# A change to a kernel

A Trainium2 kernel in raw Bass. Each change is traced through the code before it is run; then its result is given, and at the end why.

## The inputs

From the reference program:

~~~python
D_MODEL = 2048
BATCH = 1
SEQ = 256
DEPTH = 2
HEAD_DIM = 128
N_HEADS = D_MODEL // HEAD_DIM
BLOCK = 128
GRID_W = 64
ROW_WIN = 8
COL_WIN = 16
A_HEADS = N_HEADS // 2
B_HEADS = N_HEADS // 2
DIFF_QK_DIM = HEAD_DIM // 2
LAMBDA_INIT = 0.2
C_HEADS = N_HEADS // 2
C_PATTERNS = ((128, 1), (512, 4), (2048, 16))
C_GROUPS = len(C_PATTERNS)
D_HEADS = N_HEADS // 2
D_KV_HEADS = D_HEADS // 4
D_HALF_WINDOW = 128
ROPE_THETA = 500000.0
ROPE_FRACTION = 4
RMS_EPS = 1e-6
NEG_INF = -1e30
EVEN_IN_WIDTHS = (
    A_HEADS * HEAD_DIM, A_HEADS * HEAD_DIM, A_HEADS * HEAD_DIM, A_HEADS * HEAD_DIM,
    B_HEADS * 2 * DIFF_QK_DIM, B_HEADS * 2 * DIFF_QK_DIM, B_HEADS * HEAD_DIM, B_HEADS * HEAD_DIM,
)
EVEN_OUT = A_HEADS * HEAD_DIM + B_HEADS * HEAD_DIM
ODD_OUT = C_HEADS * HEAD_DIM + D_HEADS * HEAD_DIM
kernel_name = "hybrid_natten_diff_dilated_swa_encoder"
_drawn_inputs = setup_inputs
def setup_inputs(seed: int = 0) -> dict:
    key = jax.random.key(seed)
    ks = jax.random.split(key, 16)
    d = D_MODEL
    def nrm(k, shape, scale):
        return jax.random.normal(k, shape, jnp.float32) * scale
    even_in = sum(EVEN_IN_WIDTHS)
    odd_in = sum(ODD_IN_WIDTHS)
    return {
        "x": nrm(ks[0], (BATCH, SEQ, D_MODEL), 1.0),
        "l0_pre_g": 1.0 + nrm(ks[1], (d,), 0.05),
        "l0_w_in": nrm(ks[2], (d, even_in), d ** -0.5),
        "l0_rpb": nrm(ks[3], (A_HEADS, 2 * ROW_WIN - 1, 2 * COL_WIN - 1), 0.5),
        "l0_lam_q1": nrm(ks[4], (DIFF_QK_DIM,), 0.1),
        "l0_lam_k1": nrm(ks[5], (DIFF_QK_DIM,), 0.1),
        "l0_lam_q2": nrm(ks[6], (DIFF_QK_DIM,), 0.1),
        "l0_lam_k2": nrm(ks[7], (DIFF_QK_DIM,), 0.1),
        "l0_subln_g": 1.0 + nrm(ks[8], (HEAD_DIM,), 0.05),
        "l0_w_out": nrm(ks[9], (EVEN_OUT, d), EVEN_OUT ** -0.5),
        "l0_post_g": 1.0 + nrm(ks[10], (d,), 0.05),
        "l1_pre_g": 1.0 + nrm(ks[11], (d,), 0.05),
        "l1_w_in": nrm(ks[12], (d, odd_in), d ** -0.5),
        "l1_sink": nrm(ks[13], (D_HEADS,), 1.0),
        "l1_w_out": nrm(ks[14], (ODD_OUT, d), ODD_OUT ** -0.5),
        "l1_post_g": 1.0 + nrm(ks[15], (d,), 0.05),
    }
def setup_inputs(seed=0):
    import zlib
    import numpy as np
    out = dict(_drawn_inputs(seed))
    spreads = {}
    factors = {'l1_sink': 8.0}
    for name, (base, spread) in spreads.items():
        noise = np.random.default_rng([zlib.crc32(name.encode()), seed]).standard_normal(out[name].shape)
        drawn = base * np.exp(spread * noise) if base else spread * noise
        out[name] = jnp.asarray(drawn.astype(out[name].dtype))
    for name, factor in factors.items():
        out[name] = (out[name] * factor).astype(out[name].dtype)
    return out
~~~

## The kernel

This version passes the check below. Parts that the changes do not touch are left out, as marked.

~~~python
from contextlib import ExitStack
import math
import numpy as np
import concourse.bass as bass
from concourse import mybir
ALU = mybir.AluOpType
ACT = mybir.ActivationFunctionType
AX_X = mybir.AxisListType.X
F32 = mybir.dt.float32
F32R = mybir.dt.float32r
P = 128
SEQ = 256
D_MODEL = 2048
NT = SEQ // P
KT = D_MODEL // P
NB = 512
CK = 4
CHUNKS = KT // CK
HEAD = 128
UH = NB // HEAD
BODY = 3 * CHUNKS
RAW = 4
SPLIT = 3
NEG = -1.0e30
EPS = 1e-6
OUT_BLOCKS = D_MODEL // NB
GRID_W = 64
ROWS = SEQ // GRID_W
RPB_R, RPB_C = 15, 31
SCALE = HEAD ** -0.5
SCALE_B = (HEAD // 2) ** -0.5
LAMBDA_INIT = 0.2
BODIES = (5, 8)
LAYER_CHUNKS = [n * BODY + CHUNKS + OUT_BLOCKS * CHUNKS for n in BODIES]
CHUNK0 = (0, LAYER_CHUNKS[0])
ALL_CHUNKS = sum(LAYER_CHUNKS)
OUT_ORDER = ([(0, c) for c in range(3)] + [(1, c) for c in range(3)] + [(0, 3), (1, 3)]
             + [(2, c) for c in range(4)] + [(3, c) for c in range(4)])
OUT_SET = (1, 2, 0, 1)
GATE_SLOTS = (0, 1, 2, 4)
TURN_SLOTS = (1, 2, 3, 5)
OUT_SLOTS = tuple(CHUNKS + OUT_ORDER.index((n, 3)) + 1 for n in range(OUT_BLOCKS))
PROJ0 = (0, 3 * BODIES[0] + 1)
CONST_COLS = {}
_at = 0
for _name, _n in (("ident", P), ("mask_a", SEQ), ("mask_w", NT * SEQ), ("mask_g1", P), ("mask_g2", P),
                  ("mask_d", NT * SEQ), ("cos0", 256), ("sin0", 256), ("cos1", 256), ("sin1", 256)):
    CONST_COLS[_name] = (_at, _n)
    _at += _n
CONST_N = _at
class Unit:
    def __init__(self, kind, layer, body, index, step=0, mask=None):
        self.kind, self.layer, self.mask = kind, layer, mask
        self.step = step
        self.body = body + step
        self.index = index + step
        self.heads = 8 if kind == "D" else UH
    def head(self, j):
        return 4 * self.index + j
    def plain(self, j):
        return self.head(j) - (2 * UH if self.layer else 0)
    def diff(self, j):
        return self.head(j) - 2 * UH
    def at(self, j):
        return 5 + 2 * j if self.kind == "D" else 6 + 4 * j
    def stages(self, h, *offsets):
        return [j for j in range(self.heads) if h - self.at(j) in offsets]
ATTENTION = [
    ("A", 0, 1, 0, 2, None), ("B", 0, 3, 2, 2, None),
    ("W", 1, 1, 4, 2, "mask_w"), ("G", 1, 3, 6, 2, "mask_g1"), ("G", 1, 5, 8, 2, "mask_g2"),
    ("D", 1, 7, 10, 1, "mask_d"),
]
def build(nc, weights, x_nat, x_perm, consts, pre_g, post_g, rpb, lam, subln, sink, out):
    with ExitStack() as ctx:
        def sb(name, shape, dt=F32):
            return ctx.enter_context(nc.sbuf_tensor(name, shape, dt))
        def sem(name):
            return ctx.enter_context(nc.semaphore(name))
        raw = sb("raw", [P, RAW, CK * NB])
        w_hi = sb("w_hi", [P, SPLIT, CK * NB], F32R)
        w_lo = sb("w_lo", [P, SPLIT, CK * NB], F32R)
        act_hi = sb("act_hi", [P, KT, SEQ], F32R)
        act_lo = sb("act_lo", [P, KT, SEQ], F32R)
        unit = sb("unit", [P, 3, NT, NB])
        mix = sb("mix", [P, NT, D_MODEL])
        resid = sb("resid", [P, NT, D_MODEL])
        qT = sb("qT", [P, UH * SEQ])
        kT = sb("kT", [P, UH * SEQ])
        scores = sb("scores", [P, 2, NT * SEQ])
        probs = sb("probs", [P, 2, NT * SEQ])
        pT = sb("pT", [P, 2 * SEQ])
# ... lines 92 to 135 left out
        acc = [[ctx.enter_context(nc.psum_tensor(f"acc{s}_{t}", [P, NB], F32)) for t in range(NT)]
               for s in range(3)]
        bank = [ctx.enter_context(nc.psum_tensor(f"bank_{n}", [P, NB], F32)) for n in ("x", "y")]
        X, Y = bank
        names = ("consts_in x_in bias_in vecs_in resid_in postg_in out_sent "
                 "hi_ready lo_ready chunk_used proj_ready roped rope_a "
                 "turn_full turn_hi turn_taken qk_full qk_ready "
                 "s_full masked maxed negm_ready probs_ready sink_ready "
                 "map0_full map1_full map0_max map1_max map0_neg map1_neg map0_exp map1_exp b_inv b_w b_scaled "
                 "pt_full pt_ready o_full o_squared o_taken unit_done "
                 "m_new m_diff m_exp m_wsum m_rsum m_old m_scaled "
                 "pre_sq pre_sum pre_var pre_std pre_rdy lam_p lam_s lam_e lam_rdy bias_rdy negsink_rdy "
                 "y_sq y_scaled y_part y_sum y_var y_std y_rdy x_new "
                 "rs_v rs_s rs_rdy tanh_done gate_u gate_done").split()
        S = {n: sem(n) for n in names}
        landed = [sem(f"landed{i}") for i in range(RAW)]
        def const(name):
            a, n = CONST_COLS[name]
            return cst[:, a:a + n]
        ident = const("ident")
        def loops(eng, layer):
            yield None, 0, 0
            for kind, lay, body, index, count, mask in ATTENTION:
                if lay != layer:
                    continue
                if count == 1:
                    yield Unit(kind, lay, body, index, 0, mask), body, 0
                else:
                    with eng.Fori(0, count) as i:
                        yield Unit(kind, lay, body, index, i, mask), body, i
        block = ctx.enter_context(nc.Block())
        @block.sync
        def _(sp):
            for g in range(RAW):
                sp.dma_start(raw[:, g, :], weights[g]).then_inc(landed[g], 16)
            with sp.Fori(1, ALL_CHUNKS // RAW) as n:
                src = [sp.snap(n * RAW + r) for r in range(RAW)]
                free = [sp.snap(n * RAW + r - RAW + 1) for r in range(RAW)]
                for r in range(RAW):
                    sp.wait_ge(S["lo_ready"], free[r])
                    sp.dma_start(raw[:, r, :], weights[bass.ds(src[r], 1)].rearrange("a p n -> p (a n)")).then_inc(
                        landed[r], 16)
            for n in range(OUT_BLOCKS):
                cols = slice(n * NB, (n + 1) * NB)
                sp.wait_ge(S["x_new"], NT * (OUT_BLOCKS + n + 1))
                sp.dma_start(out[:, cols].rearrange("(t p) n -> p t n", p=P), resid[:, :, cols]).then_inc(S["out_sent"], 16)
            sp.wait_ge(S["out_sent"], 16 * OUT_BLOCKS)
        @block.gpsimd
        def _(pool):
            for t in range(NT):
                pool.dma_start(resid[:, t, :], x_nat[t * P:(t + 1) * P, :]).then_inc(S["x_in"], 16)
            pool.dma_start(cst[:, :], consts).then_inc(S["consts_in"], 16)
            pool.dma_start(preg[:, :, :], pre_g).then_inc(S["vecs_in"], 16)
            pool.dma_start(lamv[:, :, :].rearrange("p a b -> p (a b)"), lam.partition_broadcast(P)).then_inc(S["vecs_in"], 16)
            for t in range(NT):
                pool.dma_start(subg[:, t, :], subln.partition_broadcast(P)).then_inc(S["vecs_in"], 16)
            pool.dma_start(sinkb[:, :], sink.partition_broadcast(P)).then_inc(S["vecs_in"], 16)
            for t in range(NT):
                for half in range(2):
                    r = 2 * t + half
                    for h in range(8):
                        src = bass.AP(rpb.tensor, h * RPB_R * RPB_C + (7 - r) * RPB_C + 15 - (GRID_W - 1),
                                      [[1, GRID_W], [RPB_C, ROWS], [1, GRID_W]])
                        at = (h * NT + t) * SEQ
                        pool.dma_start(bias_in[half * 64:half * 64 + 64, at:at + SEQ].rearrange(
                            "p (j k) -> p j k", j=ROWS), src).then_inc(S["bias_in"], 16)
            pool.dma_start(postg[:, :], post_g[0].partition_broadcast(P)).then_inc(S["postg_in"], 16)
            def rotate(u, k, blk, cols, group):
                width = group // 4
                n_groups = NT * cols // group
                if cols == NB:
                    v = unit[:, blk, :, :].rearrange("p t (g c) -> p (t g) c", c=group)
                    view = lambda a: a.rearrange("p (g c) -> p g c", c=width)
                else:
                    v = unit[:, blk, :, 0:cols].rearrange("p t (g c) -> p t g c", c=group)
                    view = lambda a: a.rearrange("p (t g c) -> p t g c", t=NT, c=width)
                n = n_groups * width
                cos, sin = const(f"cos{u.layer}"), const(f"sin{u.layer}")
                if cols != NB:
                    sl = lambda a: a.rearrange("p (t g c) -> p t g c", t=NT, c=width)[:, :, 0:cols // group, :]
                    cos, sin = sl(cos), sl(sin)
                else:
                    cos, sin = view(cos), view(sin)
                rc, rs = view(rope_c[:, 0:n]), view(rope_s[:, 0:n])
                h = width // 2
                idx = (slice(None),) * (2 if cols == NB else 3)
                first, second, whole = idx + (slice(0, h),), idx + (slice(h, width),), idx + (slice(0, width),)
                count = 2 * (u.index - 2) + k
                pool.tensor_tensor(rc, v[whole], cos, ALU.mult).then_inc(S["rope_a"], 1)
                pool.tensor_tensor(rs[first], v[second], sin[first], ALU.mult).then_inc(S["rope_a"], 1)
                pool.tensor_tensor(rs[second], v[first], sin[second], ALU.mult).then_inc(S["rope_a"], 1)
                pool.wait_ge(S["rope_a"], 3 * count + 3)
                pool.tensor_tensor(v[whole], rc, rs, ALU.add).then_inc(S["roped"], 1)
            pool.wait_ge(S["consts_in"], 16)
            for layer in range(2):
                for u, _, _ in loops(pool, layer):
                    if u is None or u.kind == "A":
                        continue
                    turns = ((0, NB), (1, NB), (2, 2 * HEAD)) if u.kind == "D" else ((0, NB), (1, NB))
                    for k, (blk, cols) in enumerate(turns):
                        pool.wait_ge(S["proj_ready"], PROJ0[layer] + 3 * u.body - 2 + k)
                        pool.wait_ge(S["roped"], 2 * (u.index - 2) + k)
                        rotate(u, k, blk, cols, HEAD // 2 if layer == 0 else HEAD)
                if layer == 0:
                    pool.wait_ge(S["masked"], 2 * UH)
                    for t in range(NT):
                        pool.dma_start(resid[:, t, :], x_perm[t * P:(t + 1) * P, :]).then_inc(S["resid_in"], 16)
                    pool.wait_ge(S["y_scaled"], OUT_BLOCKS)
                    pool.dma_start(postg[:, :], post_g[1].partition_broadcast(P)).then_inc(S["postg_in"], 16)
        @block.tensor
        def _(pe):
            def half_chunk(g, buf, half, tiles, first):
                if half == 0:
                    pe.wait_ge(S["lo_ready"], g + 1)
                for kk in (2 * half, 2 * half + 1):
                    kt = first + kk
                    for t in range(NT):
                        sl = slice(t * P, (t + 1) * P)
                        cols = slice(kk * NB, (kk + 1) * NB)
                        for n, (a, w) in enumerate(((act_hi, w_hi), (act_hi, w_lo), (act_lo, w_hi))):
                            m = nc.tensor.matmul(tiles[t][:, :], a[:, kt, sl], w[:, buf, cols],
                                                 start=(kt == 0 and n == 0), stop=(kt == KT - 1 and n == 2))
                if half == 1:
                    m.then_inc(S["chunk_used"], 1)
            def turn(f, srcs):
                if f >= 2:
                    pe.wait_ge(S["turn_taken"], f - 1)
                for n, src in enumerate(srcs):
                    m = nc.tensor.transpose(bank[f % 2][:, n * P:(n + 1) * P], src, ident)
                m.then_inc(S["turn_full"], 1)
            def turn_x(layer, k):
                if layer == 1:
                    if k % 2 == 0:
                        pe.wait_ge(S["x_new"], 2 * (k // 2 + 1))
                turn(16 * layer + k, [resid[:, t, kt * P:(kt + 1) * P] for kt in (2 * k, 2 * k + 1) for t in range(NT)])
            def turn_mix(layer, c, f):
                if f == 0:
                    pe.wait_ge(S["gate_done"], 4 * layer + c + 1)
                k = 2 * c + f
                turn(16 * layer + 8 + k,
                     [mix[:, t, kt * P:(kt + 1) * P] for kt in (2 * k, 2 * k + 1) for t in range(NT)])
            def qk_fills(u, fills):
                for f in fills:
                    if u.kind == "D":
                        blk, h0 = ((0, 0), (0, 2), (1, 0), (1, 2), (2, 0))[f]
                        need = (1, 1, 2, 2, 3)[f]
                    else:
                        blk, h0 = ((0, 0), (0, 2), (1, 0), (1, 2))[f]
                        need = (1, 1, 2, 2)[f]
                    if f == 0:
                        pe.wait_ge(S["turn_taken"], 16 * u.layer + 8)
                        pe.wait_ge(S["o_taken"], u.head(0))
                    if f >= 2:
                        pe.wait_ge(S["qk_ready"], 4 * u.index + f - 1)
                    if u.kind == "A":
                        pe.wait_ge(S["proj_ready"], PROJ0[0] + 3 * (u.body - 1) + need)
                    else:
                        pe.wait_ge(S["roped"], 2 * (u.index - 2) + need)
                    for n, (h, t) in enumerate(((h0, 0), (h0, 1), (h0 + 1, 0), (h0 + 1, 1))):
                        m = nc.tensor.transpose(bank[f % 2][:, n * P:(n + 1) * P],
                                                unit[:, blk, t, h * HEAD:(h + 1) * HEAD], ident)
                    m.then_inc(S["qk_full"], 1)
            def score(u, j):
                q = qT[:, :] if j < UH else unit_out_flat
                jq, jk = j % UH, (j // UH if u.kind == "D" else j)
                pe.wait_ge(S["qk_ready"], 4 * u.index + (5 if u.kind == "D" else 4))
                if j > 0:
                    pe.wait_ge(S["masked"], u.plain(j))
                for t in range(NT):
                    lhs = q[:, jq * SEQ + t * P:jq * SEQ + (t + 1) * P]
# ... lines 306 to 312 left out
            def score_map(u, j, c):
                if c == 0:
                    pe.wait_ge(S["qk_ready"], 4 * u.index + 4)
                    if j > 0:
                        pe.wait_ge(S["map0_exp"], u.diff(j))
                else:
                    if j > 0:
                        pe.wait_ge(S["o_taken"], u.head(j))
                rows = slice(64 * c, 64 * c + 64)
                for t in range(NT):
# ... lines 323 to 326 left out
            def turn_probs(u, j):
                p = probs[:, j % 2, :]
                pe.wait_ge(S["probs_ready"], u.head(j) + 1)
                if j > 0:
                    pe.wait_ge(S["o_taken"], u.head(j))
                for t in range(NT):
                    for k in range(1 if u.kind == "G" else NT):
                        w, at = (P, t * P) if u.kind == "G" else (SEQ, k * SEQ + t * P)
                        m = nc.tensor.transpose(X[:, at:at + P], p[:, t * w + k * P:t * w + (k + 1) * P], ident)
                m.then_inc(S["pt_full"], 1)
            def weigh(u, j):
                pe.wait_ge(S["pt_ready"], u.head(j) + 1)
                if j == 0:
                    pe.wait_ge(S["proj_ready"], PROJ0[u.layer] + 3 * u.body)
                col = 2 * HEAD + (j // UH) * HEAD if u.kind == "D" else j * HEAD
                for t in range(NT):
                    if u.kind == "G":
                        m = nc.tensor.matmul(X[:, t * P:(t + 1) * P], pT[:, t * P:(t + 1) * P],
                                             unit[:, 2, t, col:col + HEAD], start=True, stop=True)
                    else:
                        for k in range(NT):
                            m = nc.tensor.matmul(X[:, t * P:(t + 1) * P], pT[:, k * SEQ + t * P:k * SEQ + (t + 1) * P],
                                                 unit[:, 2, k, col:col + HEAD], start=(k == 0), stop=(k == NT - 1))
                m.then_inc(S["o_full"], 1)
            def attention(u, h):
                if u is None:
                    return
                if u.kind == "D":
                    if h in (2, 3, 4):
# ... lines 356 to 368 left out
                for j in u.stages(h, 3):
                    turn_probs(u, j)
            pe.wait_ge(S["consts_in"], 16)
            pe.wait_ge(S["x_in"], 16 * NT)
            for layer in range(2):
                turn_x(layer, 0)
                turn_x(layer, 1)
                for u, b, i in loops(pe, layer):
                    for h in range(2 * BODY):
                        s, half = divmod(h, 2)
                        blk, c = divmod(s, CHUNKS)
                        if u is None and h < 8:
                            if 1 <= h <= 6:
                                turn_x(layer, h + 1)
                            pe.wait_ge(S["turn_taken"], 16 * layer + h + 1)
                        attention(u, h)
                        if c == 0 and half == 0:
                            if u is not None:
                                pe.wait_ge(S["proj_ready"], PROJ0[layer] + 3 * (b + i) + blk - 2)
                            elif layer == 1:
                                pe.wait_ge(S["y_scaled"], (3, 4, 2)[blk])
                        half_chunk(CHUNK0[layer] + BODY * (b + i) + s, (CHUNK0[layer] + s) % SPLIT,
                                   half, acc[blk], c * CK)
                B = BODIES[layer]
                g0 = CHUNK0[layer] + BODY * B
                for s in range(CHUNKS + len(OUT_ORDER)):
                    n, c = (-1, s) if s < CHUNKS else OUT_ORDER[s - CHUNKS]
                    tiles = acc[0 if n < 0 else OUT_SET[n]]
                    for half in range(2):
                        if half == 1 and s in TURN_SLOTS:
                            k = TURN_SLOTS.index(s)
                            if k == 0:
                                pe.wait_ge(S["o_taken"], (16, 48)[layer])
                            turn_mix(layer, k, 0)
                            turn_mix(layer, k, 1)
                        if half == 0 and c == 0:
                            if n < 3:
                                pe.wait_ge(S["proj_ready"], PROJ0[layer] + 3 * B + n - 1)
                            else:
                                pe.wait_ge(S["y_scaled"], OUT_BLOCKS * layer + 1)
                        if half == 0 and s >= CHUNKS:
                            pe.wait_ge(S["turn_taken"], 16 * layer + 8 + 2 * (c + 1))
                        half_chunk(g0 + s, (g0 + s) % SPLIT, half, tiles, c * CK)
        @block.scalar
        def _(act):
            def split_hi(at, i=0):
                if at >= ALL_CHUNKS:
                    return
                act.wait_ge(landed[at % RAW], 16 * (at // RAW + 1) + (16 * BODY // RAW) * i)
                if at >= SPLIT:
                    act.wait_ge(S["chunk_used"], at + BODY * i - SPLIT + 1)
                nc.scalar.activation(w_hi[:, at % SPLIT, :], raw[:, at % RAW, :], ACT.Copy).then_inc(S["hi_ready"], 1)
            def take(chunks, blk, dst):
                act.wait_ge(S["chunk_used"], chunks)
                for t in range(NT):
                    m = nc.scalar.activation(dst[:, t, :], acc[blk][t][:, :], ACT.Copy, scale=pre_r[:, t:t + 1])
                m.then_inc(S["proj_ready"], 1)
            def exps(u, j):
                act.wait_ge(S["negm_ready"], u.plain(j) + 1)
                if j >= 2:
                    act.wait_ge(S["pt_full"], u.head(j) - 1)
                if j == 0:
                    act.wait_ge(S["unit_done"], u.index)
                    act.wait_ge(S["pt_full"], u.head(0))
                w = P if u.kind == "G" else SEQ
                for t in range(NT):
                    m = nc.scalar.activation(probs[:, j % 2, t * w:(t + 1) * w], scores[:, j % 2, t * w:(t + 1) * w],
                                             ACT.Exp, bias=negm[:, 2 * j + t:2 * j + t + 1],
                                             accum_out=usum[:, 2 * j + t:2 * j + t + 1])
                m.then_inc(S["probs_ready"], 1)
                if u.kind == "D":
                    nc.scalar.activation(sinke[:, 2 * j:2 * j + 2], negm[:, 2 * j:2 * j + 2], ACT.Exp,
                                         bias=sinkb[:, j:j + 1]).then_inc(S["sink_ready"], 1)
            def exps_map(u, j, c):
                act.wait_ge(S[f"map{c}_neg"], u.diff(j) + 1)
                act.wait_ge(S["probs_ready"], u.head(j))
                for t in range(NT):
                    m = nc.scalar.activation(scores[:, c, t * SEQ:(t + 1) * SEQ], bank[1 - c][:, t * SEQ:(t + 1) * SEQ],
                                             ACT.Exp, bias=bneg[:, c, t:t + 1], scale=SCALE_B,
                                             accum_out=bsum[:, c, t:t + 1])
                m.then_inc(S[f"map{c}_exp"], 1)
            def attention(u, h):
                if u is None:
                    return
                if u.kind == "B":
                    for j in u.stages(h, 4):
                        act.wait_ge(S["o_full"], u.head(j) + 1)
                        act.wait_ge(S["o_squared"], u.diff(j))
                        if j == 0:
                            act.wait_ge(S["unit_done"], u.index)
                        for t in range(NT):
                            m = nc.scalar.activation(sqo[:, t * P:(t + 1) * P], X[:, t * P:(t + 1) * P], ACT.Square,
                                                     accum_out=usum[:, 2 * j + t:2 * j + t + 1])
                        m.then_inc(S["o_squared"], 1)
                    for j in u.stages(h, 1):
                        exps_map(u, j, 0)
                        exps_map(u, j, 1)
                else:
                    for j in u.stages(h, 1):
                        exps(u, j)
                if u.kind == "G" and h == 2 * BODY - 1:
                    act.wait_ge(S["m_diff"], u.index - 5)
                    nc.scalar.activation(wexp[:, :, :], dexp[:, :, :], ACT.Exp).then_inc(S["m_exp"], 1)
            def turned(f, layer):
# ... lines 473 to 484 left out
            def pre_squares(layer, t):
                if layer == 1 and t == 0:
                    act.wait_ge(S["gate_done"], CHUNKS)
                    act.wait_ge(S["x_new"], NT * OUT_BLOCKS)
                if t == 1:
                    act.wait_ge(S["pre_sq"], 2 * layer + 1)
                for n, junk in enumerate((scores_flat, probs_flat)):
                    m = nc.scalar.activation(junk, resid[:, t, n * 1024:(n + 1) * 1024], ACT.Square,
                                             accum_out=pre_ss[:, t, n:n + 1])
                m.then_inc(S["pre_sq"], 1)
# ... lines 495 to 498 left out
            for layer in range(2):
                turned(16 * layer, layer)
                turned(16 * layer + 1, layer)
                for u, b, i in loops(act, layer):
                    for s in range(BODY):
                        if s % CHUNKS == 0 and (u is not None or s > 0):
# ... lines 505 to 507 left out
                            if u is not None and s == 0:
                                act.wait_ge(S["o_full"], u.head(0))
                            if u is not None and s > 0:
                                act.wait_ge(S["qk_full"], 4 * u.index + s // 2)
                            take(CHUNK0[layer] + BODY * (b + i) + s, blk, unit[:, blk, :, :])
                        if u is None and 1 <= 2 * s <= 6:
                            turned(16 * layer + 2 * s + 1, layer)
                        attention(u, 2 * s)
                        split_hi(CHUNK0[layer] + BODY * b + s + 2, i)
                        if u is None and 1 <= 2 * s + 1 <= 6:
                            turned(16 * layer + 2 * s + 2, layer)
                        attention(u, 2 * s + 1)
                        if u is None and s in (1, 2):
                            pre_squares(layer, s - 1)
                        if u is None and s == 3:
                            act.wait_ge(S["pre_var"], layer + 1)
                            nc.scalar.activation(std[:, :], var[:, :], ACT.Sqrt).then_inc(S["pre_std"], 1)
                g0 = CHUNK0[layer] + BODY * BODIES[layer]
                for s in range(CHUNKS + len(OUT_ORDER) + 1):
                    if s == 0:
                        act.wait_ge(S["o_full"], (16, 48)[layer])
                        take(g0, 2, unit[:, 2, :, :])
                        if layer == 0:
                            act.wait_ge(S["rs_v"], 1)
                            nc.scalar.activation(bstd[:, :], row_sum[:, 16:32], ACT.Sqrt).then_inc(S["rs_s"], 1)
                    if s == CHUNKS:
                        take(g0 + CHUNKS, 0, unit_out)
                    if s in OUT_SLOTS:
                        n = OUT_SLOTS.index(s)
                        done = OUT_BLOCKS * layer + n
                        act.wait_ge(S["chunk_used"], g0 + s)
                        act.wait_ge(S["y_sq"], done)
                        for t in range(NT):
                            m = nc.scalar.activation(probs[:, t, :], acc[OUT_SET[n]][t][:, :], ACT.Square,
                                                     accum_out=y_ss[:, t, n:n + 1])
                        m.then_inc(S["y_sq"], 1)
                    if s in GATE_SLOTS:
                        c = GATE_SLOTS.index(s)
                        if c == 0:
                            act.wait_ge(S["unit_done"], (4, 11)[layer])
                        else:
                            act.wait_ge(S["gate_u"], CHUNKS * layer + c)
                        src = unit_out_flat if c == 3 else unit[:, c, :, :].rearrange("p t n -> p (t n)")
                        if c >= 2:
                            act.wait_ge(S["proj_ready"], PROJ0[layer] + 3 * BODIES[layer] + c - 2)
                        nc.scalar.activation(scores_flat, src, ACT.Tanh, scale=0.5).then_inc(S["tanh_done"], 1)
                    split_hi(g0 + s + 2) if s < CHUNKS + len(OUT_ORDER) else None
                    if s in TURN_SLOTS:
                        c = TURN_SLOTS.index(s)
                        turned(16 * layer + 8 + 2 * c, layer)
                        turned(16 * layer + 9 + 2 * c, layer)
                act.wait_ge(S["y_var"], layer + 1)
                nc.scalar.activation(std[:, :], var[:, :], ACT.Sqrt).then_inc(S["y_std"], 1)
        @block.vector
        def _(dve):
            def split_lo(at, i=0):
                if at >= ALL_CHUNKS:
                    return
                dve.wait_ge(S["hi_ready"], at + BODY * i + 1)
                nc.vector.tensor_tensor(w_lo[:, at % SPLIT, :], raw[:, at % RAW, :],
                                        w_hi[:, at % SPLIT, :].bitcast(F32), ALU.subtract).then_inc(S["lo_ready"], 1)
# ... lines 569 to 582 left out
            def take_qk(u, f):
                dve.wait_ge(S["qk_full"], 4 * u.index + f + 1)
                if u.kind == "D":
                    dst = (qT[:, 0:NB], qT[:, NB:2 * NB], unit_out_flat[:, 0:NB], unit_out_flat[:, NB:2 * NB],
                           kT[:, 0:NB])[f]
                else:
                    dst = (qT, kT)[f // 2][:, (f % 2) * NB:(f % 2 + 1) * NB]
                nc.vector.tensor_copy(dst, bank[f % 2][:, :]).then_inc(S["qk_ready"], 1)
            def mask_and_max(u, j):
                w = P if u.kind == "G" else SEQ
                dve.wait_ge(S["s_full"], u.plain(j) + 1)
                if u.kind == "A" and j == 0:
                    dve.wait_ge(S["bias_rdy"], 1)
                dve.wait_ge(S["probs_ready"], u.head(j) - 1 if j else u.head(0))
                dst = scores[:, j % 2, 0:NT * w]
                if u.kind == "G":
# ... lines 599 to 617 left out
            def max_map(u, j, c):
                dve.wait_ge(S[f"map{c}_full"], u.diff(j) + 1)
                nc.vector.reduce_max(bmax[:, c, :], bank[1 - c][:, :].rearrange("p (t n) -> p t n", t=NT),
                                     AX_X).then_inc(S[f"map{c}_max"], 1)
                dve.wait_ge(S[f"map{c}_max"], u.diff(j) + 1)
                nc.vector.tensor_scalar(bneg[:, c, :], bmax[:, c, :], -SCALE_B, None, ALU.mult).then_inc(
                    S[f"map{c}_neg"], 1)
            def combine(u, j):
                n = u.diff(j)
                dve.wait_ge(S["map0_exp"], n + 1)
                dve.wait_ge(S["map1_exp"], n + 1)
# ... lines 629 to 636 left out
                dve.wait_ge(S["b_scaled"], n + 1)
                dve.wait_ge(S["pt_full"], u.head(j) - 1 if j else u.head(0))
                for t in range(NT):
                    sl = slice(t * SEQ, (t + 1) * SEQ)
                    m = nc.vector.scalar_tensor_tensor(probs[:, j % 2, sl], scores[:, 1, sl], bw[:, t:t + 1],
                                                       scores[:, 0, sl], ALU.mult, ALU.add)
                m.then_inc(S["probs_ready"], 1)
            def take_pT(u, j):
                dve.wait_ge(S["pt_full"], u.head(j) + 1)
                dve.wait_ge(S["o_full"], u.head(j))
                n = SEQ if u.kind == "G" else 2 * SEQ
                nc.vector.tensor_copy(pT[:, 0:n], X[:, 0:n]).then_inc(S["pt_ready"], 1)
            def take_out(u, j):
                dve.wait_ge(S["o_full"], u.head(j) + 1)
                src = X[:, 0:NT * HEAD].rearrange("p (t d) -> p t d", t=NT)
                if u.kind == "G":
                    dst = unit_out[:, :, j * HEAD:(j + 1) * HEAD]
                elif u.kind == "D":
                    dst = mix[:, :, 2 * NB + j * HEAD:2 * NB + (j + 1) * HEAD]
                elif u.kind == "W":
                    dst = mix[:, :, bass.ds(NB * u.step + j * HEAD, HEAD)]
                else:
                    dst = mix[:, :, bass.ds(NB * u.index + j * HEAD, HEAD)]
                if u.kind == "B":
                    dve.wait_ge(S["o_squared"], u.diff(j) + 1)
                    nc.vector.tensor_tensor(dst, src, subg[:, :, :], ALU.mult).then_inc(S["o_taken"], 1)
                else:
                    nc.vector.tensor_scalar(dst, src, 1.0, None, ALU.mult).then_inc(S["o_taken"], 1)
            def close(u):
                if u.kind in ("A", "B"):
                    nc.vector.tensor_scalar(row_sum[:, bass.ds(8 * u.index, 8)], usum[:, 0:8], 1.0, None, ALU.mult).then_inc(S["unit_done"], 1)
                elif u.kind == "W":
                    nc.vector.tensor_scalar(row_sum[:, bass.ds(8 * u.step, 8)], usum[:, 0:8], 1.0, None, ALU.mult)
                    nc.vector.tensor_scalar(cneg[:, bass.ds(u.step, 1), :], negm[:, 0:8].rearrange("p (a n) -> p a n", a=1),
                                            1.0, None, ALU.mult).then_inc(S["unit_done"], 1)
                elif u.kind == "D":
                    dve.wait_ge(S["sink_ready"], 8)
                    nc.vector.tensor_tensor(row_sum[:, 16:32], usum[:, :], sinke[:, :], ALU.add).then_inc(S["unit_done"], 1)
                else:
                    n = u.index - 6
                    old_neg = cneg[:, bass.ds(u.step, 1), :].rearrange("p a n -> p (a n)")
                    total = row_sum[:, bass.ds(8 * u.step, 8)]
# ... lines 679 to 686 left out
                    nc.vector.tensor_tensor(total, total, wexp[:, 0, :], ALU.mult).then_inc(S["m_wsum"], 1)
                    dve.wait_ge(S["o_taken"], u.head(UH))
                    for t in range(NT):
                        old = mix[:, t, bass.ds(NB * u.step, NB)].rearrange("p (h d) -> p h d", h=UH)
                        new = unit_out[:, t, :].rearrange("p (h d) -> p h d", h=UH)
                        w = [wexp[:, k, :].rearrange("p (h t) -> p t h", t=NT)[:, t, :].unsqueeze(2).to_broadcast([P, UH, HEAD])
                             for k in range(2)]
                        nc.vector.tensor_tensor(old, old, w[0], ALU.mult)
# ... lines 695 to 699 left out
                    for t in range(NT):
                        old = mix[:, t, bass.ds(NB * u.step, NB)]
                        m = nc.vector.tensor_tensor(old, old, unit_out[:, t, :], ALU.add)
                    m.then_inc(S["unit_done"], 1)
            def attention(u, h):
                if u is None:
                    return
                if u.kind == "D":
                    fills = {2: (0, 1), 3: (2, 3), 4: (4,)}.get(h, ())
# ... lines 709 to 756 left out
            for layer in range(2):
# ... lines 758 to 777 left out
                        if layer == 0 and u is None and s == 6:
                            dve.wait_ge(S["bias_in"], 16 * 32)
                            dve.wait_ge(S["consts_in"], 16)
                            for g in range(8 * NT):
                                turned_keys, keys = (v[:, g * SEQ:(g + 1) * SEQ].rearrange("p (j k) -> p j k", j=ROWS)
                                                     for v in (bias_in, bias_a))
                                mask = const("mask_a").rearrange("p (j k) -> p j k", j=ROWS)
                                m = nc.vector.tensor_tensor(keys, turned_keys[:, :, ::-1], mask, ALU.add)
                            m.then_inc(S["bias_rdy"], 1)
                g0 = CHUNK0[layer] + BODY * BODIES[layer]
                for s in range(CHUNKS + len(OUT_ORDER) + 1):
                    if s == 0:
                        dve.wait_ge(S["unit_done"], (4, 11)[layer])
                        n = 16 if layer == 0 else 32
                        m = nc.vector.tensor_scalar(row_sum[:, 0:n], row_sum[:, 0:n], 2.0, None, ALU.mult)
                        if layer == 0:
                            up = (0.5 * (1.0 - LAMBDA_INIT)) ** -2
                            m = nc.vector.tensor_scalar(row_sum[:, 16:32], row_sum[:, 16:32], up / HEAD, up * EPS,
                                                        ALU.mult, ALU.add)
                        m.then_inc(S["rs_v"], 1)
                        dve.wait_ge(S["rs_v"], layer + 1)
                        m = nc.vector.reciprocal(row_scale[:, 0:n], row_sum[:, 0:n])
                        if layer == 0:
                            dve.wait_ge(S["rs_s"], 1)
                            m = nc.vector.reciprocal(row_scale[:, 16:32], bstd[:, :])
                        m.then_inc(S["rs_rdy"], 1)
                    if s in OUT_SLOTS:
                        n = OUT_SLOTS.index(s)
                        if n == 0:
                            dve.wait_ge(S["postg_in"], 16 * (layer + 1))
# ... lines 808 to 812 left out
                    if s in GATE_SLOTS:
                        gate(layer, GATE_SLOTS.index(s))
                    split_lo(g0 + s + 2) if s < CHUNKS + len(OUT_ORDER) else None
                    if s in TURN_SLOTS:
                        c = TURN_SLOTS.index(s)
                        turned(16 * layer + 8 + 2 * c, layer)
                        turned(16 * layer + 9 + 2 * c, layer)
# ... lines 820 to 840 left out
    def window(half):
        q = tok.reshape(NT, P).T
        ok = np.abs(q[:, :, None] - tok[None, None]) <= half
        return np.where(ok, f(0), f(NEG)).reshape(P, NT * SEQ)
# ... lines 845 to 847 left out
    for layer, (half, groups, order) in enumerate(((8, 8, np.arange(SEQ)), (16, 4, tok))):
# ... lines 849 to 855 left out
def token_order():
    return np.arange(SEQ).reshape(16, 4, 4).transpose(2, 1, 0).reshape(-1)
def in_blocks():
    a = [[base + 512 * u for base in (0, 1024, 2048)] for u in range(2)]
    b = [[base + 512 * u for base in (4096, 5120, 6144)] for u in range(2)]
    first = sum(a + b, []) + [3072, 3584, 7168, 7680]
    c = [[base + 1024 * g + 512 * u for base in (0, 3072, 6144)] for g in range(3) for u in range(2)]
    second = sum(c, []) + [10240, 10752, 11264] + [9216, 9728, 11776, 12288]
    return first, second
def pack_weights(w_ins, w_outs):
    packed = np.empty((ALL_CHUNKS, P, CK, NB), np.float32)
    g = 0
    for w_in, w_out, starts in zip(w_ins, w_outs, in_blocks()):
        places = [(w_in, s, c) for s in starts for c in range(CHUNKS)]
        places += [(w_out, n * NB, c) for n, c in OUT_ORDER]
        for w, s, c in places:
            packed[g] = w[c * CK * P:(c + 1) * CK * P, s:s + NB].reshape(CK, P, NB).transpose(1, 0, 2)
            g += 1
    return packed.reshape(ALL_CHUNKS, P, CK * NB)
def kernel(**inputs):
# ... lines 876 to 895 left out
    args = [nc.dram_tensor(k, v.shape, mybir.dt.from_np(v.dtype), kind="ExternalInput").ap() for k, v in arrays.items()]
    out = nc.dram_tensor("out_0", (SEQ, D_MODEL), F32, kind="ExternalOutput").ap()
# ... lines 898 to 903 left out
~~~

## The check

Each version is built for the chip and then run in the instruction-level simulator with its race detector on. The run must end, and the outputs must be finite and agree with the reference within bounds. A version can fail by a data race, a semaphore race, a deadlock, NaN or inf, wrong values, a read of memory that it has not written, or a refusal by the build. The simulator fills memory that was never written with NaN and refuses most reads of bytes that still belong to an earlier tile.

## Change 1, to the kernel above

~~~diff
--- before.py
+++ after.py
@@ -30,6 +30,8 @@
 SCALE = HEAD ** -0.5
 SCALE_B = (HEAD // 2) ** -0.5
 LAMBDA_INIT = 0.2
+CREDIT = 1
+CREDITED = ("o_full", "o_taken", "pt_full", "pt_ready", "probs_ready", "unit_done", "o_squared", "roped")
 BODIES = (5, 8)
 LAYER_CHUNKS = [n * BODY + CHUNKS + OUT_BLOCKS * CHUNKS for n in BODIES]
 CHUNK0 = (0, LAYER_CHUNKS[0])
@@ -40,6 +42,8 @@
 GATE_SLOTS = (0, 1, 2, 4)
 TURN_SLOTS = (1, 2, 3, 5)
 OUT_SLOTS = tuple(CHUNKS + OUT_ORDER.index((n, 3)) + 1 for n in range(OUT_BLOCKS))
+HEADS = (16, 48)
+UNITS = (4, 11)
 PROJ0 = (0, 3 * BODIES[0] + 1)
 CONST_COLS = {}
 _at = 0
@@ -56,11 +60,11 @@
         self.index = index + step
         self.heads = 8 if kind == "D" else UH
     def head(self, j):
-        return 4 * self.index + j
+        return CREDIT + UH * self.index + j
     def plain(self, j):
-        return self.head(j) - (2 * UH if self.layer else 0)
+        return UH * self.index + j - (2 * UH if self.layer else 0)
     def diff(self, j):
-        return self.head(j) - 2 * UH
+        return UH * self.index + j - 2 * UH
     def at(self, j):
         return 5 + 2 * j if self.kind == "D" else 6 + 4 * j
     def stages(self, h, *offsets):
@@ -76,6 +80,7 @@
             return ctx.enter_context(nc.sbuf_tensor(name, shape, dt))
         def sem(name):
             return ctx.enter_context(nc.semaphore(name))
+        credit = sb("credit", [P, len(CREDITED)])
         raw = sb("raw", [P, RAW, CK * NB])
         w_hi = sb("w_hi", [P, SPLIT, CK * NB], F32R)
         w_lo = sb("w_lo", [P, SPLIT, CK * NB], F32R)
@@ -182,6 +187,8 @@
             sp.wait_ge(S["out_sent"], 16 * OUT_BLOCKS)
         @block.gpsimd
         def _(pool):
+            for n, name in enumerate(CREDITED):
+                pool.memset(credit[:, n:n + 1], 0.0).then_inc(S[name], CREDIT)
             for t in range(NT):
                 pool.dma_start(resid[:, t, :], x_nat[t * P:(t + 1) * P, :]).then_inc(S["x_in"], 16)
             pool.dma_start(cst[:, :], consts).then_inc(S["consts_in"], 16)
@@ -234,7 +241,7 @@
                     turns = ((0, NB), (1, NB), (2, 2 * HEAD)) if u.kind == "D" else ((0, NB), (1, NB))
                     for k, (blk, cols) in enumerate(turns):
                         pool.wait_ge(S["proj_ready"], PROJ0[layer] + 3 * u.body - 2 + k)
-                        pool.wait_ge(S["roped"], 2 * (u.index - 2) + k)
+                        pool.wait_ge(S["roped"], CREDIT + 2 * (u.index - 2) + k)
                         rotate(u, k, blk, cols, HEAD // 2 if layer == 0 else HEAD)
                 if layer == 0:
                     pool.wait_ge(S["masked"], 2 * UH)
@@ -290,7 +297,7 @@
                     if u.kind == "A":
                         pe.wait_ge(S["proj_ready"], PROJ0[0] + 3 * (u.body - 1) + need)
                     else:
-                        pe.wait_ge(S["roped"], 2 * (u.index - 2) + need)
+                        pe.wait_ge(S["roped"], CREDIT + 2 * (u.index - 2) + need)
                     for n, (h, t) in enumerate(((h0, 0), (h0, 1), (h0 + 1, 0), (h0 + 1, 1))):
                         m = nc.tensor.transpose(bank[f % 2][:, n * P:(n + 1) * P],
                                                 unit[:, blk, t, h * HEAD:(h + 1) * HEAD], ident)
@@ -398,7 +405,7 @@
                         if half == 1 and s in TURN_SLOTS:
                             k = TURN_SLOTS.index(s)
                             if k == 0:
-                                pe.wait_ge(S["o_taken"], (16, 48)[layer])
+                                pe.wait_ge(S["o_taken"], CREDIT + HEADS[layer])
                             turn_mix(layer, k, 0)
                             turn_mix(layer, k, 1)
                         if half == 0 and c == 0:
@@ -428,7 +435,7 @@
                 if j >= 2:
                     act.wait_ge(S["pt_full"], u.head(j) - 1)
                 if j == 0:
-                    act.wait_ge(S["unit_done"], u.index)
+                    act.wait_ge(S["unit_done"], CREDIT + u.index)
                     act.wait_ge(S["pt_full"], u.head(0))
                 w = P if u.kind == "G" else SEQ
                 for t in range(NT):
@@ -453,9 +460,9 @@
                 if u.kind == "B":
                     for j in u.stages(h, 4):
                         act.wait_ge(S["o_full"], u.head(j) + 1)
-                        act.wait_ge(S["o_squared"], u.diff(j))
+                        act.wait_ge(S["o_squared"], CREDIT + u.diff(j))
                         if j == 0:
-                            act.wait_ge(S["unit_done"], u.index)
+                            act.wait_ge(S["unit_done"], CREDIT + u.index)
                         for t in range(NT):
                             m = nc.scalar.activation(sqo[:, t * P:(t + 1) * P], X[:, t * P:(t + 1) * P], ACT.Square,
                                                      accum_out=usum[:, 2 * j + t:2 * j + t + 1])
@@ -525,7 +532,7 @@
                 g0 = CHUNK0[layer] + BODY * BODIES[layer]
                 for s in range(CHUNKS + len(OUT_ORDER) + 1):
                     if s == 0:
-                        act.wait_ge(S["o_full"], (16, 48)[layer])
+                        act.wait_ge(S["o_full"], CREDIT + HEADS[layer])
                         take(g0, 2, unit[:, 2, :, :])
                         if layer == 0:
                             act.wait_ge(S["rs_v"], 1)
@@ -544,7 +551,7 @@
                     if s in GATE_SLOTS:
                         c = GATE_SLOTS.index(s)
                         if c == 0:
-                            act.wait_ge(S["unit_done"], (4, 11)[layer])
+                            act.wait_ge(S["unit_done"], CREDIT + UNITS[layer])
                         else:
                             act.wait_ge(S["gate_u"], CHUNKS * layer + c)
                         src = unit_out_flat if c == 3 else unit[:, c, :, :].rearrange("p t n -> p (t n)")
@@ -658,7 +665,7 @@
                 else:
                     dst = mix[:, :, bass.ds(NB * u.index + j * HEAD, HEAD)]
                 if u.kind == "B":
-                    dve.wait_ge(S["o_squared"], u.diff(j) + 1)
+                    dve.wait_ge(S["o_squared"], CREDIT + u.diff(j) + 1)
                     nc.vector.tensor_tensor(dst, src, subg[:, :, :], ALU.mult).then_inc(S["o_taken"], 1)
                 else:
                     nc.vector.tensor_scalar(dst, src, 1.0, None, ALU.mult).then_inc(S["o_taken"], 1)
@@ -787,7 +794,7 @@
                 g0 = CHUNK0[layer] + BODY * BODIES[layer]
                 for s in range(CHUNKS + len(OUT_ORDER) + 1):
                     if s == 0:
-                        dve.wait_ge(S["unit_done"], (4, 11)[layer])
+                        dve.wait_ge(S["unit_done"], CREDIT + UNITS[layer])
                         n = 16 if layer == 0 else 32
                         m = nc.vector.tensor_scalar(row_sum[:, 0:n], row_sum[:, 0:n], 2.0, None, ALU.mult)
                         if layer == 0:
~~~

### Trace

1. The hunks, in order.
 - Constants: `CREDIT = 1`, `CREDITED` (eight semaphore names), `HEADS = (16, 48)`, `UNITS = (4, 11)`.
 - `Unit`: `head` gains `CREDIT`; `plain` and `diff` are rewritten without `head`.
 - A new SBUF tensor `credit`, [128, 8] fp32, placed before `raw`.
 - Pool: eight one-column memsets, each incrementing one credited semaphore by 1, ahead of the first DMA.
 - Pool and PE waits on `roped`: plus `CREDIT`.
 - PE tail wait on `o_taken`: `CREDIT + HEADS[layer]`.
 - ACT waits on `unit_done` (three places), `o_squared` and the tail `o_full`: plus `CREDIT`.
 - DVE waits on `o_squared` and on `unit_done` at the tail: plus `CREDIT`.

2. Arithmetic of `Unit`. `UH = NB // HEAD = 4`, so `UH * self.index + j` is the old `head`. `plain` was head minus 8 in layer 1 and is the same number now; `diff` likewise. The waits through them on `s_full`, `masked`, `negm_ready` and `map0_*` therefore keep their values, and none of those semaphores is in `CREDITED`. `HEADS` and `UNITS` hold the literals they replace.

3. Is every printed use of `head(j)` a wait on a credited semaphore? `o_taken` in `qk_fills`, `score_map`, `turn_probs` and `close`; `probs_ready` in `turn_probs`, `mask_and_max` and `exps_map`; `pt_ready` in `weigh`; `pt_full` in `exps`, `combine` and `take_pT`; `o_full` in `take_pT`, `take_out`, the ACT squares and the ACT take guard. All five names are in `CREDITED`. No printed line uses `head` as an address: `take_out` uses `u.index`, `u.step` and `j`, and `weigh` uses `j`.

4. The other direction: is there a printed wait on a credited name with neither `head` nor `CREDIT`? `unit_done` is awaited in `exps`, in the squares, at the gate slot and at the DVE tail, all altered. `o_squared` is awaited in two places and `roped` in two, all altered. The tail waits on `o_full` and `o_taken` are altered. None is missed among the printed lines. Left-out parts of `attention`, `close`, `combine`, `gate`, `score`, `score_map`, `mask_and_max` and `turned` may hold further uses; they cannot be judged.

5. First trip, unit A (index 0), j = 0. PE `qk_fills` waits `o_taken >= head(0) = 1`, formerly 0. Who can supply it? DVE increments `o_taken` only in `take_out`, after `o_full >= 2`, which comes from a `weigh` later in PE's own stream. Only the Pool memset can meet this wait, so it is unambiguous. Pool waits for nothing before the memsets, so it cannot block for ever.

6. `probs_ready`. DVE `mask_and_max(0)` waits `>= head(0) = 1`. ACT's first increment follows `negm_ready >= 1`, which depends on that very maximum, so again only the credit fits. For j = 1 the wait is `head(1) - 1 = 1`, already met. PE `turn_probs(0)` waits 2: credit plus the first `exps`. Could two `exps` without the credit meet it? No, because `exps(0)` lies behind DVE's wait for the credit.

7. `pt_full` and `unit_done`. ACT `exps(0)` waits `unit_done >= 1 + 0` and `pt_full >= 1`. PE's first `pt_full` increment needs `probs_ready >= 2`, hence this `exps`; DVE's first `unit_done` comes from `close`, after heads that `exps` feeds. Both waits are met by credits only. At j = 2 the wait is `pt_full >= head(2) - 1 = 2`: credit plus turn 0, the same event as the old value 1.

8. `o_full` and `pt_ready`. DVE `take_pT(0)` waits `pt_full >= 2` and `o_full >= 1`. PE's first `o_full` comes after `pt_ready >= 2`, so the credit alone meets `o_full >= 1`. ACT's `o_full >= head(0) = 1` before its first guarded `take` also falls to the credit. For `pt_ready` nobody waits for the bare credit first: PE waits 2, and the increments are one from Pool and one from DVE. Could two DVE increments substitute? `take_pT(1)` waits `o_full >= 2`, which needs `weigh(0)`, itself behind `pt_ready >= 2`. So exactly credit plus first copy is required, in either order, and the wait covers both.

9. `o_squared` and `roped`, first used in unit B (index 2). ACT waits `o_squared >= 1 + diff(0) = 1`; the only other incrementer is ACT itself, later. DVE then waits 2, after the square. Pool's first rotate waits `roped >= 1 + 0 + 0 = 1`, its own memset; PE's fill needs `1 + 1 = 2`, the first rotated block. For k = 1 Pool waits 2, so the previous add has finished before `rope_c` is rewritten.

10. A middle trip: unit G, index 6, j = 1. `head(1) = 26`. `weigh` waits `pt_ready >= 27`: 25 earlier copies plus this head's copy plus the credit gives 27. `take_out` waits `o_full >= 27` the same way. In `close`, `o_taken >= head(4) = 29` means 28 heads taken, which is all of units 0 to 6.

11. Last trip: unit D, index 10, j = 7. `head(7) = 48`; `take_out` waits `o_full >= 49`; the tail waits `o_taken >= 49` and `unit_done >= 12` mean 48 heads and 11 closes. Layer 0 ends at 17 and 5. `roped` for D, `1 + 16 + 3 = 20`: units B (2 x 2) and W, G (6 x 2) give 16, plus D's 3, plus the credit. These agree.

12. Is the memset legal, and does it touch anything? A GpSimd memset into SBUF is a listed operation, and the increment is 1, attached to an engine instruction. The columns of `credit` are disjoint and no line reads them. The neighbours after it are `dma_start` calls on other buffers. The Trainium skill says an engine-attached update fires at completion, so the credit is a true event. The Q7 hazard that the GPSIMD page gives for consecutive Pool instructions concerns reading partitions another core wrote; nothing reads here, and the columns written are disjoint.

13. Space: 32 bytes per partition are added. The declarations at lines 92 to 135 are left out, so the total cannot be formed; the growth is negligible. The new tensor comes first and shifts `raw` and the rest by a multiple of 4 bytes, which keeps fp32 operands aligned.

14. Weighing. Every credited semaphore starts one higher and every printed wait on it rises by one. The weakest-looking place is `pt_ready`, where Pool and DVE increments have no bare-credit wait between them; `take_pT(1)`'s `dve.wait_ge(S["o_full"], u.head(j))` keeps a second DVE increment from replacing the credit. What remains open is a left-out line that uses `head` as an index, such as the bias slice in `mask_and_max`, or that waits on a credited name with a bare number. On the printed lines the forecast is a pass.

Verdict before the run: it passes the check (chance of passing: 80 in 100).

### Result

The version passed the check.

## Why change 1 passed

A near version deadlocked:

~~~text
DeadlockException: Deadlock detected!
simulate(): machine quiescent with 9 timeline(s) still parked — deadlock:
  Core 0: DVE waits for PE, PE waits for DVE.
  The program has branches, so an instruction said to be still to come may never run.
  Core 0: DVE is stuck at I-7689 (FusedRegOps, just before kernel.py:671): o_full (Sem137) is 1 and must be >= 2. PE I-925 (Matmult, kernel.py:355) would add 1, but comes 4 instructions after I-921, where PE is stuck; 27 more instructions would add to it.
[cut]
~~~

From that version to this one:

~~~diff
--- before.py
+++ after.py
@@ -32,5 +32,5 @@
 LAMBDA_INIT = 0.2
 CREDIT = 1
-CREDITED = ("o_full", "o_taken", "pt_full", "probs_ready", "unit_done", "o_squared", "roped")
+CREDITED = ("o_full", "o_taken", "pt_full", "pt_ready", "probs_ready", "unit_done", "o_squared", "roped")
 BODIES = (5, 8)
 LAYER_CHUNKS = [n * BODY + CHUNKS + OUT_BLOCKS * CHUNKS for n in BODIES]
~~~

The rule comes from the code: `head` now starts at `CREDIT`, so every semaphore waited on through `u.head(j)` needs one matching increment outside its per-head loop. The memset loop over `CREDITED` supplies it on Pool before Pool waits for anything.

`pt_ready` is the easiest place to lose this. Its printed wait is `pe.wait_ge(S["pt_ready"], u.head(j) + 1)`, which is 2 at the first head, while DVE's `take_pT` has added only 1. With `"pt_ready"` in the tuple, credit plus copy makes 2. A second DVE copy cannot stand in, because `take_pT` for j = 1 first waits `o_full >= 2`.

The near version's tuple lacks that name, so the count stops at 1. Its message says DVE needs `o_full` at 2 and finds 1, the credit alone. The increment would come from PE I-925, 4 instructions after I-921, where PE is stuck. The non-G branch of `weigh` issues four matmuls and increments on the last, so I-921 is likely the wait in front of them. The shown message does not print the semaphore at I-921; `pt_ready` follows from the one differing line. PE then waits for a copy that DVE cannot make before PE's own matmul.

On a chip. No chip run of this version is shown, and a pass in the simulator leaves that open.

The trace in hindsight. The forecast was right. Step 8 decided it: it sets `weigh`'s wait of 2 against one Pool credit and one DVE copy, which is the balance the near version breaks. The values recounted agree: `head(1) = 26` and 27 in unit 6, 29 in `close`, 48 and 49 in unit 10, 12 closes with the credit, and 20 for `roped`.

Steps 3, 4 and 14 left open whether unprinted lines use `head` as an index or wait on a credited name without the offset. The pass settles that no such use fails the check. Step 13 left the space total unformed, and the successful build settles that.

To carry over. When a shared count helper gains an offset, list every semaphore waited on through it and confirm that each receives the extra increment, then check the first wait numerically.
